# A change to a kernel

A Trainium2 kernel in raw Bass. Each change is traced through the code before it is run; then its result is given, and at the end why.

## The inputs

From the reference program:

~~~python
D_MODEL = 1024
BATCH = 1
SEQ = 256
DEPTH = 2
CTX_LEN = 256
GRID_W = 64
DIFF_HEADS = 4
DIFF_HD = 64
DIFF_VD = 2 * DIFF_HD
MLA_HEADS = 8
MLA_NOPE = 64
MLA_ROPE = 32
MLA_VD = 64
MLA_Q_RANK = 384
MLA_KV_RANK = 256
FOURIER_GROUPS = 4
FOURIER_GROUP_DIM = 128
N_BRANCHES = 3
D_FF = 2816
Q_BLOCK = 128
ROPE_BASE = 10000.0
RMS_EPS = 1e-6
N_MOD = 9
DIFF_Q_W = DIFF_HEADS * 2 * DIFF_HD
DIFF_V_W = DIFF_HEADS * DIFF_VD
FOURIER_W = FOURIER_GROUPS * FOURIER_GROUP_DIM
MLA_OUT_W = MLA_HEADS * MLA_VD
IN_SIZES = (DIFF_Q_W, DIFF_Q_W, DIFF_V_W, MLA_Q_RANK, MLA_KV_RANK, MLA_ROPE, FOURIER_W, N_BRANCHES * D_MODEL)
IN_WIDTH = sum(IN_SIZES)
kernel_name = 'hybrid_diff_mla_fourier_macaron_dit'
_drawn_inputs = setup_inputs
def setup_inputs(seed: int = 0) -> dict:
    key = jax.random.key(seed)
    ks = jax.random.split(key, 24)
    def nrm(k, shape, s):
        return jax.random.normal(k, shape, jnp.float32) * s
    def gain(k, shape):
        return 1.0 + 0.02 * jax.random.normal(k, shape, jnp.float32)
    return {
        'x': nrm(ks[0], (BATCH, SEQ, D_MODEL), 1.0),
        'c': nrm(ks[1], (BATCH, D_MODEL), 1.0),
        'ctx': nrm(ks[2], (BATCH, CTX_LEN, D_MODEL), 1.0),
        'c_ctx': nrm(ks[3], (D_MODEL,), 1.0),
        'ada_w': nrm(ks[4], (DEPTH, D_MODEL, N_MOD * D_MODEL), 0.5 * D_MODEL ** -0.5),
        'ada_b': nrm(ks[5], (DEPTH, N_MOD * D_MODEL), 0.02),
        'norm_g': gain(ks[6], (DEPTH, 3, D_MODEL)),
        'ffn_w_in': nrm(ks[7], (DEPTH, 2, D_MODEL, 2 * D_FF), D_MODEL ** -0.5),
        'ffn_w_out': nrm(ks[8], (DEPTH, 2, D_FF, D_MODEL), D_FF ** -0.5),
        'w_in': nrm(ks[9], (DEPTH, D_MODEL, IN_WIDTH), D_MODEL ** -0.5),
        'diff_lambda': nrm(ks[10], (DEPTH, 4, DIFF_HD), 0.1),
        'diff_subln_g': gain(ks[11], (DEPTH, DIFF_VD)),
        'mla_q_norm_g': gain(ks[12], (DEPTH, MLA_Q_RANK)),
        'mla_w_uq': nrm(ks[13], (DEPTH, MLA_Q_RANK, MLA_HEADS * (MLA_NOPE + MLA_ROPE)), MLA_Q_RANK ** -0.5),
        'mla_kv_norm_g': gain(ks[14], (DEPTH, MLA_KV_RANK)),
        'mla_w_ukv': nrm(ks[15], (DEPTH, MLA_KV_RANK, MLA_HEADS * (MLA_NOPE + MLA_VD)), MLA_KV_RANK ** -0.5),
        'w_branch_diff': nrm(ks[16], (DEPTH, DIFF_V_W, D_MODEL), DIFF_V_W ** -0.5),
        'w_branch_mla': nrm(ks[17], (DEPTH, MLA_OUT_W, D_MODEL), MLA_OUT_W ** -0.5),
        'w_branch_fourier': nrm(ks[18], (DEPTH, FOURIER_W, D_MODEL), FOURIER_W ** -0.5),
        'w_out': nrm(ks[19], (DEPTH, D_MODEL, D_MODEL), D_MODEL ** -0.5),
        'final_norm_g': gain(ks[20], (D_MODEL,)),
    }
def setup_inputs(seed=0):
    import zlib
    import numpy as np
    out = dict(_drawn_inputs(seed))
    spreads = {}
    factors = {'norm_g': 6.937,
     'diff_lambda': 8.0,
     'diff_subln_g': 8.0,
     'mla_q_norm_g': 8.0,
     'mla_w_uq': 2.765,
     'mla_kv_norm_g': 8.0,
     'final_norm_g': 2.957}
    for name, (base, spread) in spreads.items():
        noise = np.random.default_rng([zlib.crc32(name.encode()), seed]).standard_normal(out[name].shape)
        drawn = base * np.exp(spread * noise) if base else spread * noise
        out[name] = __import__('jax').numpy.asarray(drawn.astype(out[name].dtype))
    for name, factor in factors.items():
        out[name] = (out[name] * factor).astype(out[name].dtype)
    return out
~~~

## The kernel

This version passes the check below. Parts that the changes do not touch are left out, as marked.

~~~python
import math
from contextlib import ExitStack, nullcontext
import concourse.bass as bass
from concourse import mybir
import numpy as np
F32 = mybir.dt.float32
F32R = mybir.dt.float32r
ACT = mybir.ActivationFunctionType
ALU = mybir.AluOpType
AX_X = mybir.AxisListType.X
ds = bass.ds
P = 128
D_MODEL, SEQ, CTX_LEN, DEPTH, GRID_W = 1024, 256, 256, 2, 64
TOK = CTX_LEN + SEQ
DC = D_MODEL // P
# ... lines 16 to 33 left out
CTX, LAT = slice(0, CTX_LEN), slice(CTX_LEN, TOK)
# ... lines 35 to 47 left out
    def add(kind, n, w, job=True):
# ... lines 49 to 110 left out
def build(nc, A):
    M = MARKS
    with ExitStack() as ctx:
# ... lines 114 to 124 left out
        S = sb("scratch", [P, 8192])
        mods = sb("mods", [P, 2, DEPTH * MODT])
# ... lines 127 to 215 left out
        mods_ready = sem("mods_ready")
# ... lines 217 to 248 left out
        dve_chain = sem("dve_chain")
# ... lines 250 to 255 left out
        def width(both):
            return slice(0, TOK) if both else LAT
# ... lines 258 to 279 left out
            return out
        def loop(eng, n):
            return eng.Fori(0, n) if n > 1 else nullcontext(0)
        def item_list(l, heads):
            items, pairs = [], []
            for h in range(heads):
                for cols, nk in [(LAT, TOK)] + ([(CTX, CTX_LEN)] if l < DEPTH - 1 else []):
                    for t in range(2):
                        items.append((h, len(pairs), t, cols.start + t * P, nk))
                    pairs.append((h, cols, nk))
            return items, pairs
        def mla_extras(l, t):
            per = 2 * len(item_list(l, 1)[0])
            i, s = divmod(t, per)
            head = 2 * i + 2 if s == per // 2 else 2 * i + 3 if s == per - 1 else None
            halves = [(i + 1, p) for p in range(4) if s == per * p // 8 and i + 1 < MLA_HEADS // 2]
            return (head if head is not None and head < MLA_HEADS else None), halves
        def head_squares(h):
            return SC[:, 512 * h:512 * (h + 1)]
        @block.sync
        def _(sp):
            at = {k: 0 for k in KINDS}
            W = (1024, 1024)
# ... lines 303 to 309 stand in the diff
                        seen[kind] += 1
                        slot = u % RAW
                        if u >= RAW:
                            sp.wait_ge(split_ready, 2 * (u - RAW) + 2 + i * (2 * len(body)))
                        src = A[kind][nth] if n == 1 else \
                            A[kind][ds(i * per[kind] + nth, 1)].rearrange("a p n -> p (a n)")
                        if w[0] == w[1]:
                            dst = raw[:, slot, :, 0:w[0]]
                            src = src.rearrange("p (h n) -> p h n", h=2)
                        else:
                            dst = raw[:, slot].rearrange("p h n -> p (h n)")[:, 0:w[0] + w[1]]
                        sp.dma_start(dst, src).then_inc(raw_loaded[slot], 16)
                for k in per:
                    at[k] += per[k] * n
            sp.dma_start(vec[:], A["vec"]).then_inc(c_loaded, 16)
            sp.dma_start(adab[:], A["ada_b"]).then_inc(c_loaded, 16)
            load_units(0, [("ada", W)] * 2)
            sp.dma_start(x[:, :, CTX], A["ctxT"]).then_inc(x_loaded, 16)
            sp.dma_start(x[:, :, LAT], A["xT"]).then_inc(x_loaded, 16)
            load_units(2, [("ada", W)] * 2)
            for dst, src in ((gains[:], A["norm_g"]),
                             (gfin[:], A["final_g"]), (gsub[:], A["sub_g"]), (gq[:], A["q_g"]),
                             (gkv[:], A["kv_g"]), (rope_d[:], A["rope_d"]), (rope_m[:], A["rope_m"]),
                             (SD[:, 0:512], A["lam"])):
                sp.dma_start(dst, src).then_inc(consts_loaded, 16)
# ... lines 335 to 344 left out
            for l in range(DEPTH):
# ... lines 346 to 348 left out
                for e in phase_end:
                    sp.wait_ge(phase_end[e], WALLS * l + 1)
                sp.dma_start(ROT_D, A["rot_d"]).then_inc(tables_loaded, 16)
# ... lines 352 to 354 left out
                for e in phase_end:
                    sp.wait_ge(phase_end[e], WALLS * l + 6)
                sp.dma_start(SD[:, 0:1280], A["dft"]).then_inc(tables_loaded, 16)
# ... lines 358 to 360 left out
            sp.wait_ge(y_ready, Y_TOTAL)
            sp.dma_start(A["out"], out_y).then_inc(out_stored, 16)
            sp.wait_ge(out_stored, 16)
        @block.tensor
        def _(pe):
# ... lines 366 to 377 left out
            def wtile(u, h, k, n=P):
                cols = slice(k * n, (k + 1) * n)
# ... lines 380 to 385 left out
            def ada_unit(u, un, a, i=0, per=0):
                if un == 0:
                    pe.wait_ge(ada_staged, a + i)
                for h in range(2):
                    half(u, h, i, per)
                    for kk in range(4):
                        c = cz[:, 4 * h + kk, 4:76] if un == 0 else cz[:, 4 * h + kk, 0:72]
                        cols = slice(256 * kk, 256 * kk + 256)
# ... lines 394 to 437 left out
                    u += 2
                c0 = done["chunk"]
                x_norm(l, k)
                if m["ada"]:
                    ada_turn(m["a"])
                cols = width(l < DEPTH - 1 or k == 0)
                pair_free(q)
                pair_free(q + 1)
                for h in range(2):
                    half(u, h)
                    half(u + 1, h)
                for c in range(DC):
                    pe.wait_ge(ylo_ready, FREE_NX + c0 + c + 1)
                    for j in range(2):
                        for h in range(2):
                            ins = product(ps[:, 2 * ((q + j) % 2) + h, cols], wtile(u + j, h, c), xnh[:, c, cols],
                                          xnl[:, c, cols], c == 0, c == DC - 1)
                            if c == DC - 1:
                                ins.then_inc(half_used, 1)
            def ffn(l, k):
                both = l < DEPTH - 1 or k == 0
                cols = width(both)
# ... lines 460 to 466 stand in the diff
                                if kind == "ada":
                                    ada_unit(u, p // 2, a0, i, per)
                                    continue
                                b = pair_free(q0 + j, i, jobs)
                                for h in range(2):
                                    half(u, h, i, per)
                                    feature_tile(u, h, ps[:, b + h, cols], 0, DC, True, True, xnh, xnl, cols
                                                 ).then_inc(half_used, 1)
                                j += 1
                            if a0 is not None:
# ... lines 477 to 483 stand in the diff
                            for h in range(2):
                                half(u, h, i, 4)
                                for kk in range(nf // 2):
                                    c = h * (nf // 2) + kk
                                    if c == nf - 1:
                                        pe.wait_ge(h_ready, FREE + m["f"])
                                    ins = product(ps[:, b, cols], wtile(u, h, kk), hh[:, c, cols], hl[:, c, cols],
                                                  c == 0, c == nf - 1)
                                ins.then_inc(half_used, 1)
            def proj(u, q, cols0, cols1=None):
                b = pair_free(q)
                for h, cols in ((0, cols0), (1, cols1 or cols0)):
                    half(u, h)
                    feature_tile(u, h, ps[:, b + h, cols], 0, DC, True, True, xnh, xnl, cols).then_inc(half_used, 1)
            def proj_tokens(u, q, k, hi, lo, then=None):
                b = pair_free(q)
                half(u, 0)
                half(u, 1)
                for t in range(TOK // P):
                    rows = slice(t * P, (t + 1) * P)
                    out = ps[:, b + t // 2, (t % 2) * 256:(t % 2) * 256 + 256]
                    for h in range(2):
                        for kk in range(k // 2):
                            c = h * (k // 2) + kk
                            w = slice(kk * 256, kk * 256 + 256)
# ... lines 509 to 535 left out
            def diff_attention(l):
# ... lines 537 to 552 left out
                for t in range(len(items) + 3):
# ... lines 554 to 557 left out
                    if t >= 3 and items[t - 3][2] == 1:
                        h, g, _, _, nk = items[t - 3]
                        outputs(a0 + t - 3, g0 + g, nk, slice(0, P), slice(h * P, (h + 1) * P))
# ... lines 561 to 563 left out
            def mla_half(l, i, p):
# ... lines 565 to 569 left out
                else:
                    b, cols, k, hi, lo = pair_free(q + 1), slice(0, TOK), KVC, CKh, CKl
                half(u + p // 2, h)
                feature_tile(u + p // 2, h, ps[:, b + h, cols], 0, k, True, True, hi, lo, cols).then_inc(half_used, 1)
            def mla_attention(l):
# ... lines 575 to 590 left out
                for t in range(len(items) + 3):
# ... lines 592 to 595 left out
                    if t >= 3 and items[t - 3][2] == 1:
                        h, g, _, _, nk = items[t - 3]
                        outputs(a0 + t - 3, g0 + g, nk, slice(64 * (h % 2), 64 * (h % 2) + 64),
                                slice(h * MLA_VD, (h + 1) * MLA_VD))
# ... lines 600 to 642 left out
            for l in range(DEPTH):
# ... lines 644 to 650 left out
                for j in range(2):
                    proj(u + j, q + j, slice(0, TOK))
# ... lines 653 to 661 left out
                    proj_tokens(u + 2 + j, q + 2 + j, DC, xnh, xnl, lambda t: rotation(4 * j + t))
                phase_wall(pe, "pe", walls)
                diff_attention(l)
                phase_wall(pe, "pe", walls)
                pe.wait_ge(part_lo, PARTS * l + 5)
                norm([(head_squares(h), width(both), 1) for h in range(DIFF_HEADS)])
                phase_wall(pe, "pe", walls)
                m = M[("latent", l)]
                u, q = m["u"], m["q"]
                proj(u, q, width(both))
                proj(u + 1, q + 1, width(both), slice(0, TOK))
                proj(u + 2, q + 2, slice(0, TOK))
                pe.wait_ge(part_lo, PARTS * l + 6)
                norm([(SB[:, 0:512], width(both), QC), (SB[:, 512:1024], slice(0, TOK), KVC)])
                phase_wall(pe, "pe", walls)
                pe.wait_ge(ylo_ready, FREE_NX + done["chunk"])
                m = M[("mla", l)]
                for j in range(2):
                    proj_tokens(m["u"] + j, m["q"] + j, KVC, CKh, CKl)
                mla_attention(l)
                phase_wall(pe, "pe", walls)
                fourier(l)
                phase_wall(pe, "pe", walls)
# ... lines 685 to 691 stand in the diff
                        half(u, 0, i, 12)
                        feature_tile(u, 0, ps[:, b, cols], 0, DC, True, True, xnh, xnl, cols).then_inc(half_used, 1)
                        half(u, 1, i, 12)
                        feature_tile(u, 1, ps[:, b + 1, cols], 0, 4, True, True, yh, yl, cols).then_inc(half_used, 1)
                m = M[("wout", l)]
                pair_free(m["q"])
                pair_free(m["q"] + 1)
                for c in range(DC):
                    pe.wait_ge(ylo_ready, FREE_NX + done["chunk"] + c + 1)
                    for j in range(2):
                        u, h = m["u"] + j, c // 4
                        if c % 4 == 0:
                            half(u, h)
                        ins = product(ps[:, 2 * ((m["q"] + j) % 2), cols], wtile(u, h, c % 4), xnh[:, c, cols],
                                      xnl[:, c, cols], c == 0, c == DC - 1)
                        if c % 4 == 3 and (j == 0 or h):
                            ins.then_inc(half_used, 1 + j)
                done["chunk"] += DC
                for j in range(2, DC):
                    u = m["u"] + j
                    b = pair_free(m["q"] + j)
                    for h in range(2):
# ... lines 714 to 721 left out
        def _(act):
# ... lines 723 to 739 left out
            def used(u, h, i=0, per=0):
                act.wait_ge(half_used, 2 * u + h + 1 + i * (2 * per))
            def ada_stage(u, a, i=0, per=0):
                used(u, 1, i, per)
                act.wait_ge(ada_turned, a + i)
                nc.scalar.copy(ada_rows[:], ps[0:72, B_ADA, 0:256]).then_inc(ada_staged, 1)
            def square(d, cols, b, m, i=0):
                act.wait_ge(acc_ready, FREE + d - 1 + i)
                nc.scalar.activation(sq[:, b, cols], x[:, m, cols], ACT.Square).then_inc(sq_ready, 1)
            def sqrt_table():
                act.wait_ge(rstd_ready, done["norm"])
                link(nc.scalar.activation(spare[:], eps[:], ACT.Sqrt))
            def norm(groups, chunks, tmp=None, ahead_=False):
                if not ahead_:
                    sqrt_table()
                done["norm"] += 1
                act.wait_ge(stat_done, done["norm"])
                k = 0
                for n, (cols, dim) in enumerate(groups):
                    nt_ = (cols.stop - cols.start) // P
                    ins = nc.scalar.activation(sd[:, k:k + nt_], ps[:, B_ST, 2 * k:2 * (k + nt_):2], ACT.Sqrt,
                                               bias=eps[:], scale=1.0 / dim)
# ... lines 762 to 768 stand in the diff
                else:
                    for b, dst, cols in chunks:
                        round_chunk(b, dst, cols, 0, tmp)
                        done["y"] += 1
            def round_chunk(b, dst, cols, c, y):
                act.wait_ge(y_ready, done["y"] + 1 + c)
                nc.scalar.copy(dst[:, cols], y[:, b, cols]).then_inc(yhi_ready, 1)
            def x_norm(l, k):
                both = l < DEPTH - 1 or k < 2
                cols = width(both)
                act.wait_ge(half_used, 2 * M[("pre", l, k)]["u"])
                norm([(cols, D_MODEL)], lambda c, j: (j, xnh[:, ds(c, 1), :].rearrange("p a n -> p (a n)"), cols),
                     ahead_=True)
            def norm_and_pair(l, k):
                m = M[("pre", l, k)]
                sqrt_table()
                if m["ada"]:
                    round_unit(m["u"] + 2)
                    round_unit(m["u"] + 3)
                    ada_stage(m["u"] + 1, m["a"])
                x_norm(l, k)
            def hidden(u, q, f, fl, cols, i=0, per=0, jobs=0, n=1):
                b = f % 2
                round_half(u + 2, 0, i, per, n)
                used(u, 0, i, per)
                act.wait_ge(psum_free, FREE + q - 1 + i * jobs)
                nc.scalar.activation(sil[:, b, cols], ps[:, 2 * (q % 2), cols], ACT.Silu).then_inc(silu_ready, 1)
                round_half(u + 2, 1, i, per, n)
                act.wait_ge(psum_free, FREE + q + 1 + i * jobs)
                nc.scalar.copy(tile(hh, i * jobs + fl)[:, cols], ht[:, b, cols]).then_inc(hhi_ready, 1)
            def ffn(l, k):
                both = l < DEPTH - 1 or k == 0
                cols = width(both)
                pre = M[("pre", l, 2 * k)]
                for j in range(2):
                    hidden(pre["u"] + 2 * pre["ada"] + j, pre["q"] + j, pre["f"] + j, j, cols)
                for part, nf in enumerate(F_HALVES):
# ... lines 806 to 812 stand in the diff
                                if kind == "ada":
                                    round_unit(u + 2, i, per, n)
                                    if p // 2:
                                        ada_stage(u, a0, i, per)
                                    continue
                                hidden(u, q0 + j, f0 + j, fl0 + j, cols, i, per, jobs, n)
                                j += 1
                    m = M[("down", l, k, part)]
                    down(m, cols, part == 1)
            def tile(t, c):
                return t[:, c, :] if isinstance(c, int) else t[:, ds(c, 1), :].rearrange("p a n -> p (a n)")
# ... lines 824 to 830 stand in the diff
                            if final:
                                act.wait_ge(psum_free, FREE + q + 1 + i * 4)
                                act.wait_ge(acc_ready, FREE + d - 1 + i * 4)
                                nc.scalar.activation(sq[:, j % 2, cols], tile(x, i * 4 + j)[:, cols], ACT.Square
                                                     ).then_inc(sq_ready, 1)
            def scores_exp(a, banks, dst, scale, nk):
                act.wait_ge(negmax_ready, a + 1)
                if a >= 2:
                    act.wait_ge(tr_done, a - 1)
                for m, bank in enumerate(banks):
                    ins = nc.scalar.activation(dst[m][:, 0:nk], ps[:, bank, 0:nk], ACT.Exp, bias=nm[:, a % 2, m:m + 1],
                                               scale=scale, accum_out=sm[:, a % 2, m:m + 1])
                ins.then_inc(exp_done, 1)
            def copy_transposed(a, g, t, nk):
                act.wait_ge(tr_done, a + 1)
                if g >= 2:
                    act.wait_ge(pv_done, g - 1)
                nc.scalar.copy(WT[:, g % 2, 0:nk // P, t * P:(t + 1) * P],
                               ps[:, B_TR, 0:nk].rearrange("p (k n) -> p k n", n=P)).then_inc(wt_ready, 1)
            def diff_q(l, h):
                cols = width(l < DEPTH - 1)
                if h >= 2:
                    act.wait_ge(qk_done, done["item"] + (h - 1) * len(item_list(l, 1)[0]))
# ... lines 854 to 922 left out
            for l in range(DEPTH):
# ... lines 924 to 945 left out
                norm([(cols, Q_RANK), (slice(0, TOK), KV_RANK)],
                     [(c % 4, CNh[:, c, :], cols) for c in range(QC)]
                     + [((QC + c) % 4, CKh[:, c, :], slice(0, TOK)) for c in range(KVC)], nx)
# ... lines 949 to 952 left out
                for j in range(2):
                    round_unit(u + 2 + j)
                mla_attention(l)
                phase_wall(act, "act", walls)
                for c in range(4):
                    nc.scalar.copy(YMh[:, c, cols], YM[:, c, cols]).then_inc(part_hi, 1)
                u = M[("four", l)]["u"]
                for j in range(2):
                    round_unit(u + 2 + j)
                k0 = done["four"]
                jobs = [(g, sc_) for g in range(FG) for sc_, _ in streams(both)]
                for t in range(len(jobs) + 1):
                    if t < len(jobs):
                        act.wait_ge(ab_done, k0 + t + 1)
                        if k0 + t >= 2:
                            act.wait_ge(yf_done, k0 + t - 1)
                        nc.scalar.copy(AB[:, t % 2].rearrange("p t n -> p (t n)"), ps[:, 4 + t % 2, :]
                                       ).then_inc(ab_ready, 1)
                    if t >= 1:
                        g, sc_ = jobs[t - 1]
                        act.wait_ge(yf_done, k0 + t)
                        nc.scalar.copy(YFh[:, g, sc_], ps[:, 6 + (t - 1) % 2, 0:SEQ]).then_inc(yf_hi, 1)
# ... lines 975 to 981 stand in the diff
                        used(u, 0, i, 12)
                        act.wait_ge(psum_free, FREE + q - 1 + i * 12)
                        nc.scalar.activation(sig[:, j % 2, cols], ps[:, 2 * (q % 2), cols], ACT.Sigmoid
                                             ).then_inc(sig_ready, 1)
                act.wait_ge(half_used, 2 * M[("wout", l)]["u"] - 1)
                for c in range(DC):
                    act.wait_ge(merge_ready, FREE + 2 * (m["g"] // NB + c + 1))
                    nc.scalar.copy(xnh[:, c, cols], MG[:, c, cols]).then_inc(yhi_ready, 1)
                down(M[("wout", l)], cols, True)
                norm_and_pair(l, 2)
                ffn(l, 1)
            norm([(LAT, D_MODEL)], [])
        @block.gpsimd
        def _(pool):
            walls, done = [0], dict(norm=0, chunk=0, chain=0)
            def link(ins):
                done["chain"] += 1
                ins.then_inc(pool_chain, 1)
                pool.wait_ge(pool_chain, done["chain"])
# ... lines 1001 to 1007 stand in the diff
                        nc.gpsimd.tensor_tensor(acc[:, cols], acc[:, cols], sq[:, j, cols], ALU.add
                                                ).then_inc(acc_ready, 1)
            def lo_chunk(c, dst, hi, cols, src):
                pool.wait_ge(yhi_ready, done["chunk"] + 1 + c)
                nc.gpsimd.tensor_tensor(dst[:, cols], src, hi[:, cols].bitcast(F32), ALU.subtract
                                        ).then_inc(ylo_ready, 1)
            def tile(t, c):
                return t[:, ds(c, 1), :].rearrange("p a n -> p (a n)")
# ... lines 1016 to 1022 stand in the diff
            nc.gpsimd.memset(ones[:], 1.0).then_inc(ylo_ready, FREE_NX)
            nc.gpsimd.memset(eps[:], RMS_EPS)
            link(nc.gpsimd.memset(ident[:], 0.0))
            nc.gpsimd.affine_select(out=ident[:], in_=ident[:], compare_op=ALU.not_equal, fill=1.0, base=0,
                                    pattern=[[-1, P]], channel_multiplier=1).then_inc(acc_ready, FREE)
            pool.wait_ge(acc_ready, FREE)
            sum_squares(0, slice(0, TOK))
            for l in range(DEPTH):
                both = l < DEPTH - 1
                cols = width(both)
                x_norm(True)
                sum_squares(M[("down", l, 0, 1)]["d"], slice(0, TOK))
                x_norm(True)
                phase_wall(pool, "pool", walls)
                nc.gpsimd.memset(QM[64:P, :, 0].bitcast(F32), 0.0)
                nc.gpsimd.memset(QM[0:64, :, 1].bitcast(F32), 0.0)
                phase_wall(pool, "pool", walls)
                phase_wall(pool, "pool", walls)
                done["norm"] += 1
                for h in range(DIFF_HEADS):
                    lo_chunk(0, YDl[:, h, :], YDh[:, h, :], cols, nx_d[:, h % 4, cols])
                    done["chunk"] += 1
                phase_wall(pool, "pool", walls)
                done["norm"] += 1
                for c in range(QC + KVC):
                    if c < QC:
                        lo_chunk(0, CNl[:, c, :], CNh[:, c, :], cols, nx[:, c % 4, cols])
                    else:
                        lo_chunk(0, CKl[:, c - QC, :], CKh[:, c - QC, :], slice(0, TOK), nx[:, c % 4, :])
# ... lines 1052 to 1060 left out
        def _(dve):
            walls, done = [0], dict(norm=0, group=0, chunk=0, item=0, pair=0, part=0, head=0, qhead=0, four=0,
                                    chain=0, rot=0, y=0)
            def link(ins):
                done["chain"] += 1
                ins.then_inc(dve_chain, 1)
                dve.wait_ge(dve_chain, done["chain"])
            def split_half(u, h, i=0, per=0, n=1):
                if u >= len(UNITS):
                    return
                w = ahead(u, per, n)[h]
                dve.wait_ge(hi_ready, 2 * u + h + 1 + i * (2 * per))
                nc.vector.tensor_tensor(wl[:, u % 2, h, 0:w], raw[:, u % RAW, h, 0:w],
                                        wh[:, u % 2, h, 0:w].bitcast(F32), ALU.subtract).then_inc(split_ready, 1)
            def split_unit(u, i=0, per=0, n=1):
                for h in range(2):
                    split_half(u, h, i, per, n)
            def used(u, h, i=0, per=0):
                dve.wait_ge(half_used, 2 * u + h + 1 + i * (2 * per))
            def tile(t, c):
                return t[:, c, :] if isinstance(c, int) else t[:, ds(c, 1), :].rearrange("p a n -> p (a n)")
            def ada_vectors(a, i=0):
                dve.wait_ge(ada_turned, a + 1 + i)
                dve.wait_ge(mods_ready, a + i)
                nc.vector.tensor_reduce(ada_sum[:].rearrange("p (c e) -> p c e", c=2),
                                        ps[:, B_T, 0:144].rearrange("p (c e z) -> p c e z", c=2, z=2)[:, :, 0:4, :],
                                        axis=AX_X, op=ALU.add).then_inc(ada_summed, 1)
                dve.wait_ge(ada_summed, a + 1 + i)
                t = slice(4 * a, 4 * a + 4) if isinstance(i, int) else ds(i * 4 + 4 * a, 4)
                out = mods[:, :, t].rearrange("p v (u c) -> p c u v", c=2)
                bias = adab[:, t].rearrange("p (u c) -> p c u", c=2)
                for v_ in range(2):
                    ins = nc.vector.tensor_tensor(out[:, :, :, v_],
                                                  ada_sum[:].rearrange("p (c u v) -> p c u v", c=2, u=2)[:, :, :, v_],
                                                  bias, ALU.add)
                ins.then_inc(mods_ready, 1)
            def norm(groups, tmp):
                done["norm"] += 1
                dve.wait_ge(std_ready, done["norm"])
                n = sum((cols.stop - cols.start) // P for cols, _ in groups)
                nc.vector.reciprocal(rs[:, 0:n], sd[:, 0:n]).then_inc(rstd_ready, 1)
                k = 0
                for cols, chunks in groups:
# ... lines 1104 to 1110 stand in the diff
                                if j:
                                    scaled(j - 1, i * 4 + j - 1, tmp, *chunks(i * 4 + j - 1))
                        done["chunk"] += DC
                        done["y"] += DC
                    else:
                        for c in range(len(chunks) + 1):
                            if c < len(chunks):
                                by_rstd((k + c) % 4, row, cols, c, tmp, *chunks[c])
                            if c:
                                scaled((k + c - 1) % 4, c - 1, tmp, *chunks[c - 1])
                        k += len(chunks)
                        done["chunk"] += len(chunks)
                        done["y"] += len(chunks)
                    done["group"] += 1
                    dve.drain().then_inc(rb_used, 1)
            def by_rstd(b, row, cols, c, tmp, src, by_stream, dst=None):
                if dst is None:
                    dve.wait_ge(ylo_ready, FREE_NX + done["chunk"] - 3 + c)
                nc.vector.tensor_tensor(tmp[:, b, cols], src[:, cols], row, ALU.mult).then_inc(nt_ready, 1)
            def scaled(b, c, tmp, src, by_stream, dst=None):
                dve.wait_ge(nt_ready, done["y"] + 1 + c)
                for st, scale, shift in by_stream:
                    out = tmp[:, b, st] if dst is None else dst
# ... lines 1134 to 1137 left out
                ins.then_inc(y_ready, 1)
            def norm_scale(l, k):
                both = l < DEPTH - 1 or k < 2
                t0 = l * MODT + 3 * k * DC
                dve.wait_ge(mods_ready, (t0 + 2 * DC) // 4)
                for _, s_ in streams(both):
                    link(nc.vector.tensor_scalar(amul[:, s_, :], mods[:, s_, t0 + DC:t0 + 2 * DC], 1.0, None, ALU.add))
                    link(nc.vector.tensor_tensor(amul[:, s_, :], amul[:, s_, :],
                                                 gains[:, (l * 3 + k) * DC:(l * 3 + k + 1) * DC], ALU.mult))
            def x_norm(l, k):
                both = l < DEPTH - 1 or k < 2
                t0 = l * MODT + 3 * k * DC
                def chunk(c):
                    return (tile(x, c), [(st, amul[:, s_, ds(c, 1)], mods[:, s_, ds(c + t0, 1)])
                                         for st, s_ in streams(both)])
                norm([(width(both), chunk)], nx)
            def gate(l, k, half_it, both):
                t0 = l * MODT + (3 * k + 2) * DC
                dve.wait_ge(mods_ready, (t0 + DC) // 4)
                for _, s_ in streams(both):
                    link(nc.vector.tensor_scalar(ghalf[:, s_, :], mods[:, s_, t0:t0 + DC], 0.5 if half_it else 1.0,
                                                 None, ALU.mult))
            def down(m, both):
# ... lines 1161 to 1167 stand in the diff
                            used(u, 1, i, 4)
                            c = i * 4 + j
                            for st, s_ in streams(both):
                                g = ghalf[:, s_, c:c + 1] if isinstance(c, int) else ghalf[:, s_, ds(c, 1)]
                                xt = tile(x, c)[:, st]
                                ins = nc.vector.scalar_tensor_tensor(out=xt, in0=ps[:, 2 * (q % 2), st], scalar=g,
                                                                     in1=xt, op0=ALU.mult, op1=ALU.add)
                            ins.then_inc(psum_free, 1)
                            split_half(u + 2, 1, i, 4, n)
            def norm_and_pair(l, k):
                m = M[("pre", l, k)]
                norm_scale(l, k)
                if m["ada"]:
                    split_unit(m["u"] + 2)
                    split_unit(m["u"] + 3)
                x_norm(l, k)
                if m["ada"]:
                    ada_vectors(m["a"])
            def hidden(u, q, f, fl, cols, i=0, per=0, jobs=0, n=1):
                b = f % 2
                split_half(u + 2, 0, i, per, n)
                dve.wait_ge(silu_ready, f + 1 + i * jobs)
                used(u, 1, i, per)
                dve.wait_ge(h_ready, FREE + f - 1 + i * jobs)
                nc.vector.tensor_tensor(ht[:, b, cols], sil[:, b, cols], ps[:, 2 * (q % 2) + 1, cols], ALU.mult
                                        ).then_inc(psum_free, 1)
                split_half(u + 2, 1, i, per, n)
                dve.wait_ge(hhi_ready, f + 1 + i * jobs)
                fl = i * jobs + fl
                nc.vector.tensor_tensor(tile(hl, fl)[:, cols], ht[:, b, cols], tile(hh, fl)[:, cols].bitcast(F32),
                                        ALU.subtract).then_inc(h_ready, 1)
            def ffn(l, k):
                both = l < DEPTH - 1 or k == 0
                cols = width(both)
                pre = M[("pre", l, 2 * k)]
                for j in range(2):
                    hidden(pre["u"] + 2 * pre["ada"] + j, pre["q"] + j, pre["f"] + j, j, cols)
                for part, nf in enumerate(F_HALVES):
# ... lines 1206 to 1212 stand in the diff
                                if kind == "ada":
                                    split_unit(u + 2, i, per, n)
                                    continue
                                hidden(u, q0 + j, f0 + j, fl0 + j, cols, i, per, jobs, n)
                                j += 1
                            if a0 is not None:
                                ada_vectors(a0, i)
                    if part == 0:
                        gate(l, 2 * k, True, both)
                    down(M[("down", l, k, part)], both)
            def evacuate(q, copies):
                for dst, src in copies[:-1]:
                    nc.vector.tensor_copy(dst, src)
                nc.vector.tensor_copy(*copies[-1]).then_inc(psum_free, 1)
            def values(u, q, col):
                used(u, 1)
                evacuate(q, [(Vt[:, 2 * b:2 * b + 2, col:col + 256],
                              ps[:, 2 * (q % 2) + b, :].rearrange("p (t n) -> p t n", t=2)) for b in range(2)])
            def rope(rows, src, rot, table, tmp, signal):
                done["rot"] += 1
                dve.wait_ge(rot_done, done["rot"])
                nc.vector.tensor_tensor(tmp, rot, table[rows, 1, :], ALU.mult)
# ... lines 1235 to 1262 left out
            def diff_q(l, h):
# ... lines 1264 to 1266 left out
                for m, rows in enumerate((slice(0, 64), slice(64, P))):
# ... lines 1268 to 1270 left out
            def diff_attention(l):
# ... lines 1272 to 1274 left out
                for t in range(len(items) + 3):
# ... lines 1276 to 1282 left out
                    if t >= 3 and items[t - 3][2] == 1:
                        h, g = items[t - 3][:2]
                        take_output(g0 + g, Qf[:, h, pairs[g][1]], slice(0, P))
# ... lines 1286 to 1311 left out
            def mla_attention(l):
# ... lines 1313 to 1319 left out
                for t in range(len(items) + 3):
# ... lines 1321 to 1327 left out
                    if t >= 3 and items[t - 3][2] == 1:
                        h, g = items[t - 3][:2]
                        rows = slice(64 * (h % 2), 64 * (h % 2) + 64)
# ... lines 1331 to 1370 left out
            for l in range(DEPTH):
# ... lines 1372 to 1379 left out
                for j in range(4):
                    split_unit(u + 2 + j)
                    used(u + j, 1)
                    c_, dst = (cols, Qf) if j < 2 else (slice(0, TOK), Kf)
                    evacuate(q + j, [(dst[:, 2 * (j % 2) + b, c_], ps[:, 2 * ((q + j) % 2) + b, c_]) for b in range(2)])
                for c in range(8):
                    src = (Qf if c < 4 else Kf)[:, c % 4, LAT]
                    rope(slice(0, P), src, ps[:, 4 + c % 2, 0:SEQ], rope_d, SD[:, 256 * (c % 2):256 * (c % 2) + 256],
# ... lines 1388 to 1409 left out
                for j in range(3):
# ... lines 1411 to 1413 left out
                    c0_, c1_ = (cols if j < 2 else slice(0, TOK)), (cols if j < 1 else slice(0, TOK))
# ... lines 1415 to 1426 left out
                norm([(cols, [(CQ[:, c, :], [(cols, gq[:, l * QC + c:l * QC + c + 1], None)])
                              for c in range(QC)]),
                      (slice(0, TOK), [(CQ[:, QC + c, :], [(slice(0, TOK), gkv[:, l * KVC + c:l * KVC + c + 1], None)])
# ... lines 1430 to 1437 left out
                m = M[("mla", l)]
                for j in range(2):
                    split_unit(m["u"] + 2 + j)
                    values(m["u"] + j, m["q"] + j, 256 * j)
                mla_attention(l)
                phase_wall(dve, "dve", walls)
                for c in range(4):
                    done["part"] += 1
                    dve.wait_ge(part_hi, done["part"])
                    nc.vector.tensor_tensor(YMl[:, c, cols], YM[:, c, cols], YMh[:, c, cols].bitcast(F32),
                                            ALU.subtract).then_inc(part_lo, 1)
                m = M[("four", l)]
                for j in range(2):
                    split_unit(m["u"] + 2 + j)
                    used(m["u"] + j, 1)
                    q = m["q"] + j
                    evacuate(q, [(Ff[:, 2 * j + b, cols], ps[:, 2 * (q % 2) + b, cols]) for b in range(2)])
                jobs = [(g, sc_) for g in range(FG) for sc_, _ in streams(both)]
                for t, (g, sc_) in enumerate(jobs):
                    done["four"] += 1
                    dve.wait_ge(yf_hi, done["four"])
                    nc.vector.tensor_tensor(YFl[:, g, sc_], ps[:, 6 + t % 2, 0:SEQ], YFh[:, g, sc_].bitcast(F32),
# ... lines 1460 to 1466 stand in the diff
                        n_add = 2 * (m["g"] // NB) + 2 * (j // NB) + i * 8
                        split_unit(u + 2, i, 12, 2)
                        dve.wait_ge(sig_ready, m["g"] + j + 1 + i * 12)
                        used(u, 1, i, 12)
                        s_, y_ = sig[:, j % 2, cols], ps[:, 2 * (q % 2) + 1, cols]
                        dst = tile(MG, mm)[:, cols]
                        if b == 0:
                            nc.vector.tensor_tensor(dst, s_, y_, ALU.mult).then_inc(psum_free, 1)
                        else:
                            dve.wait_ge(merge_ready, FREE + n_add)
                            nc.vector.tensor_tensor(prod[:, b - 1, cols], s_, y_, ALU.mult).then_inc(psum_free, 1)
                            dve.wait_ge(psum_free, FREE + q + 1 + i * 12)
                            dve.wait_ge(merge_ready, FREE + n_add + b - 1)
                            nc.vector.tensor_tensor(dst, dst, prod[:, b - 1, cols], ALU.add).then_inc(merge_ready, 1)
                for c in range(DC):
                    done["chunk"] += 1
                    dve.wait_ge(yhi_ready, done["chunk"])
                    nc.vector.tensor_tensor(xnl[:, c, cols], MG[:, c, cols], xnh[:, c, cols].bitcast(F32),
                                            ALU.subtract).then_inc(ylo_ready, 1)
                gate(l, 1, False, both)
                down(M[("wout", l)], both)
                norm_and_pair(l, 2)
# ... lines 1489 to 1578 left out
    I = {k: _np.asarray(v_) for k, v_ in inputs.items()}
# ... lines 1580 to 1598 left out
~~~

## The check

Each version is built for the chip and then run in the instruction-level simulator with its race detector on. The run must end, and the outputs must be finite and agree with the reference within bounds. A version can fail by a data race, a semaphore race, a deadlock, NaN or inf, wrong values, a read of memory that it has not written, or a refusal by the build. The simulator fills memory that was never written with NaN and refuses most reads of bytes that still belong to an earlier tile.

## Change 1, to the kernel above

~~~diff
--- before.py
+++ after.py
@@ -303,7 +303,7 @@
             def load_units(u0, body, n=1):
                 per = {k: sum(b[0] == k for b in body) for k, _ in body}
                 assert n == 1 or (len(body) % RAW == 0 and u0 >= RAW)
-                with loop(sp, n) as i:
+                for i in range(n):
                     seen = dict.fromkeys(per, 0)
                     for j, (kind, w) in enumerate(body):
                         u, nth = u0 + j, at[kind] + seen[kind]
@@ -460,7 +460,7 @@
                 for part, nf in enumerate(F_HALVES):
                     for u0, q0, f0, a0, body, n in up_runs(l, k, part):
                         per, jobs = len(body), body.count("up")
-                        with loop(pe, n) as i:
+                        for i in range(n):
                             j = 0
                             for p, kind in enumerate(body):
                                 u = u0 + p
@@ -477,7 +477,7 @@
                                 ada_turn(a0, i)
                     m = M[("down", l, k, part)]
                     pe.wait_ge(h_ready, FREE + m["f"] - 1)
-                    with loop(pe, DC // 4) as i:
+                    for i in range(DC // 4):
                         for j in range(4):
                             u = m["u"] + j
                             b = pair_free(m["q"] + j, i, 4)
@@ -685,7 +685,7 @@
                 m = M[("merge", l)]
                 cols = width(both)
                 ys = ((YDh, YDl), (YMh, YMl), (YFh, YFl))
-                with loop(pe, 2) as i:
+                for i in range(2):
                     for j in range(12):
                         u, (yh, yl) = m["u"] + j, ys[j % NB]
                         b = pair_free(m["q"] + j, i, 12)
@@ -762,7 +762,7 @@
                     k += nt_
                 ins.then_inc(std_ready, 1)
                 if callable(chunks):
-                    with act.Fori(0, DC // 4) as i:
+                    for i in range(DC // 4):
                         for j in range(4):
                             round_chunk(*chunks(i * 4 + j, j), i * 4 + j, nx)
                     done["y"] += DC
@@ -806,7 +806,7 @@
                     for u0, q0, f0, a0, body, n in up_runs(l, k, part):
                         per, jobs = len(body), body.count("up")
                         fl0 = f0 - (pre["f"] if part == 0 else M[("up", l, k, part)]["f"])
-                        with loop(act, n) as i:
+                        for i in range(n):
                             j = 0
                             for p, kind in enumerate(body):
                                 u = u0 + p
@@ -824,7 +824,7 @@
             def down(m, cols, final):
                 end = m["u"] + DC >= len(UNITS)
                 for first, n in ([(0, 1), (4, 1)] if end else [(0, DC // 4)]):
-                    with loop(act, n) as i:
+                    for i in range(n):
                         for j in range(first, first + 4):
                             u, q, d = m["u"] + j, m["q"] + j, m["d"] + j
                             round_unit(u + 2, i, 4, n)
@@ -975,7 +975,7 @@
                 done["four"] += len(jobs)
                 phase_wall(act, "act", walls)
                 m = M[("merge", l)]
-                with loop(act, 2) as i:
+                for i in range(2):
                     for j in range(12):
                         u, q = m["u"] + j, m["q"] + j
                         round_unit(u + 2, i, 12, 2)
@@ -1001,7 +1001,7 @@
             def sum_squares(d, cols, n=DC):
                 pool.wait_ge(stat_done, done["norm"])
                 link(nc.gpsimd.memset(acc, 0.0))
-                with pool.Fori(0, DC // 2) as i:
+                for i in range(DC // 2):
                     for j in range(2):
                         pool.wait_ge(sq_ready, d + j + 1 + i * 2)
                         pool.wait_ge(acc_ready, FREE + d + j + i * 2)
@@ -1016,7 +1016,7 @@
             def x_norm(both):
                 cols = width(both)
                 done["norm"] += 1
-                with pool.Fori(0, DC // 4) as i:
+                for i in range(DC // 4):
                     for j in range(4):
                         lo_chunk(i * 4 + j, tile(xnl, i * 4 + j), tile(xnh, i * 4 + j), cols, nx[:, j, cols])
                 done["chunk"] += DC
@@ -1104,7 +1104,7 @@
                     dve.wait_ge(rb_ready, done["group"] + 1)
                     row = ps[:, (B_RB, B_ADA)[done["group"] % 2], cols]
                     if callable(chunks):
-                        with dve.Fori(0, DC // 4) as i:
+                        for i in range(DC // 4):
                             for j in range(5):
                                 if j < 4:
                                     by_rstd(j, row, cols, i * 4 + j, tmp, *chunks(i * 4 + j))
@@ -1161,7 +1161,7 @@
                 dve.wait_ge(psum_free, FREE + m["q"])
                 end = m["u"] + DC >= len(UNITS)
                 for first, n in ([(0, 1), (4, 1)] if end else [(0, DC // 4)]):
-                    with loop(dve, n) as i:
+                    for i in range(n):
                         for j in range(first, first + 4):
                             u, q = m["u"] + j, m["q"] + j
                             split_half(u + 2, 0, i, 4, n)
@@ -1206,7 +1206,7 @@
                     for u0, q0, f0, a0, body, n in up_runs(l, k, part):
                         per, jobs = len(body), body.count("up")
                         fl0 = f0 - (pre["f"] if part == 0 else M[("up", l, k, part)]["f"])
-                        with loop(dve, n) as i:
+                        for i in range(n):
                             j = 0
                             for p, kind in enumerate(body):
                                 u = u0 + p
@@ -1460,7 +1460,7 @@
                                             ALU.subtract).then_inc(yf_ready, 1)
                 phase_wall(dve, "dve", walls)
                 m = M[("merge", l)]
-                with loop(dve, 2) as i:
+                for i in range(2):
                     for j in range(12):
                         u, q, b = m["u"] + j, m["q"] + j, j % NB
                         mm = i * 4 + j // NB
~~~

### Trace

1. Hunks in order.
 - sync `load_units`: `loop(sp, n)` becomes `range(n)`; raw slots, `raw_loaded`, `split_ready`, DRAM index `i * per[kind] + nth`.
 - tensor `ffn` up runs: `ada_unit`, `pair_free`, `half_used`, `ada_turn(a0, i)`.
 - tensor down: `range(DC // 4)`, 2 trips; PSUM pairs, `hh`, `hl`.
 - tensor merge: 2 trips of 12 units.
 - scalar `norm` with callable chunks: 2 trips of 4, `xnh`, `nx`, `yhi_ready`.
 - scalar `ffn`, `down`, merge: `sil`, `hh`, `sq`, `sig`, `ada_rows`.
 - gpsimd `sum_squares` (4 trips of 2) and `x_norm` (2 of 4): `acc`, `xnl`.
 - vector `norm`, `down`, `ffn`, merge: `nx`, `x`, `hl`, `MG`, `mods`, `ada_sum`, with `mods_ready`, `ada_summed`, `psum_free`, `h_ready`.
 In every hunk `i` turns from a loop register value into a Python int.

2. Loads. `seen = dict.fromkeys(per, 0)` stands inside the loop, so it is reset on each trip. Trip 0 reads `A[kind][nth]` through `ds(0 + nth, 1)`, trip 1 through `ds(per[kind] + nth, 1)`. The slot is `u % RAW` with `u = u0 + j`; since `len(body) % RAW == 0` the true unit on trip i has the same slot. The wait adds `i * (2 * len(body))`, right for an int. `at[k] += per[k] * n` comes after the loop. The addresses and waits match the looped form.

3. Tensor down. With `i` = 0, j = 0..3 the units are `m["u"]+0..3`; with `i` = 1 `half(u, h, i, 4)` and `pair_free(m["q"] + j, i, 4)` get an offset of 4. Bank parity `q % 2` is unchanged because 4 is even. The body of `half` is left out. The printed vector counterpart, `used`, waits for `2*u+h+1+i*(2*per)`, pure arithmetic. Merge steps by 12 units, also even. `hh[:, c, cols]` there does not depend on `i`. Nothing printed changes.

4. Do the tile helpers survive an int? Vector and scalar: `t[:, c, :] if isinstance(c, int) else t[:, ds(c, 1), :].rearrange(...)`. At trip 1, j = 2 of a norm, c = 6 gives `x[:, 6, :]`, the same bytes and shape [P, TOK] as the ds form. Gpsimd keeps `ds(c, 1)` with c = 0..7, whose length is 1 for an int as well. The scalars `amul[:, s_, ds(c, 1)]` and `mods[:, s_, ds(c + t0, 1)]` remain [P, 1]. In `down`, `ghalf[:, s_, c:c + 1]` uses c = 4..7 on the second trip. Here the int branch uses the whole index, including the part from `i`.

5. `sum_squares`: the trips wait `sq_ready` at d+1, d+2, then d+3, d+4, up to d+8; `acc_ready` waits rise alongside from `FREE + d` to `FREE + d + 7`. Each addition increments `acc_ready` once and waits for the preceding one. The chain holds unrolled.

6. Vector norm: trip 0 runs `by_rstd` for c = 0..3 and `scaled` for 0..3; trip 1 has 4..7. `done["chunk"] += DC` and `done["y"] += DC` follow the loop, so both bases are constant within it, and the `c` argument carries the progress: waits for `ylo_ready` at `FREE_NX + done["chunk"] - 3 + c` and `nt_ready` at `done["y"] + 1 + c`. No double counting arises.

7. `hidden`: the waits use `f + 1 + i * jobs` and `q - 1 + i * jobs`, and the destination index is `i * jobs + fl`. Vector does `fl = i * jobs + fl` locally, once per call, so nothing accumulates across trips. Buffer `b = f % 2` comes from the base f, as it did in the looped form. No change.

8. `ada_vectors(a0, i)` in the vector up runs. The waits are `dve.wait_ge(ada_turned, a + 1 + i)` and `dve.wait_ge(mods_ready, a + i)`, correct for each trip. The destination is `t = slice(4 * a, 4 * a + 4) if isinstance(i, int) else ds(i * 4 + 4 * a, 4)`. Does the int branch include `i`? It does not. Formerly an int `i` meant 0 only: either the default, or `nullcontext(0)` for n = 1. Now trip 1 is also an int.
 By hand with a0 = a:
 - trip 0 writes mods tiles 4a..4a+3;
 - trip 1 should write 4a+4..4a+7 but writes 4a..4a+3 again, with `adab` of the same wrong tiles;
 - the last trip n-1 likewise.
 Afterwards tiles 4a+4 to 4a+4n-1 have not been written by this run.

9. Is there a run with n > 1 and an `a0`? `up_runs` and the schedule are left out. There are `DEPTH * MODT` tiles; with `N_MOD` = 9 and DC = 8 that is 72 per layer, 144 in all, hence 36 turns of 4 tiles. The first four ada units printed amount to two turns, and `norm_and_pair` makes one turn per call. Most turns therefore belong to the up runs, where `ada_unit(u, p // 2, a0, i, per)` and `ada_turn(a0, i)` step one turn per trip. The `ds(i * 4 + 4 * a, 4)` branch has no use except for these runs. Multi-trip ada runs are strongly indicated, though their exact a0 and n cannot be read.

10. Does something else catch the missing tiles, such as a hang or race? `ins.then_inc(mods_ready, 1)` still fires once per trip, so `dve.wait_ge(mods_ready, (t0 + DC) // 4)` in `gate` and `(t0 + 2 * DC) // 4` in `norm_scale` pass. The repeated writes to 4a..4a+3 are all on the vector engine. Each waits for the previous one through `mods_ready`, and trip 1's write of `ada_sum` comes after trip 0's additions completed. The `mods` reads printed are also vector reads behind those counts. No race or deadlock is produced.

11. First use of the missing tiles. In layer 0, `gate(0, 0, True, both)` reads tiles 16..23 (turns 4 and 5), and the following `norm_scale` for k = 1 reads 32..39 (turns 8 and 9), with shifts 24..31. Whichever lie at trip 1 or later of a run are unwritten SBUF, filled with NaN in the simulator; no printed line clears `mods`. If that read is not itself refused, `tensor_scalar` carries NaN into `ghalf` or `amul`. `scalar_tensor_tensor` would then put it into `x`, or `scaled` would put it into `nx` and the matmuls. Nothing on that route masks NaN, so the output would receive it if no read on the way is refused.

12. Would it be finite instead? Only if the skipped tiles held earlier values. `mods` is a dedicated tensor from `sb("mods", ...)`, and each tile has a single intended writer, so finite leftovers are unlikely.

13. Merge and scalar hunks, briefly: `sig[:, j % 2]`, `n_add = ... + i * 8`, `mm = i * 4 + j // NB` and the `used(u, 1, i, 12)` waits are arithmetic in `i` and give the same numbers. `ada_stage` uses `a + i` only in its wait and copies from a fixed bank.

14. Weighing. All hunks but one keep addresses and counts. The vector up run drops `i` from the `mods` slice, on every schedule, with all waits still satisfied. The forecast is that NaN from unwritten modulation columns appears in the computation; being reported as an unwritten read is the near alternative, wrong finite values a distant one.

Verdict before the run: it produces NaN or inf (chance of passing: 4 in 100).

### Result

The version failed with a data race.

~~~text
RaceCondition: Single-core race (core 0)
READ(mods) without proper synchronization with prior op WRITE(mods) which is DVE instruction #166, but this READ is only synchronized with DVE instructions through #164.
Prior Instruction I-18679 : DVE TensorTensor out=[dt.float32@mods_set+164:[[288, 128], [1, 2], [2, 2]]] in=[dt.float32@ada_sum_set+1:[[8, 128], [2, 4]], dt.float32@ada_bias_set+20:[[144, 128], [1, 2], [2, 2]]] op=AluOpType.add  update:S[mods_ready]++1
Current Instruction I-18681 : DVE TensorScalarPtr wait:S[mods_ready]>=6 out=[dt.float32@gate_half_set+8:[[16, 128], [1, 8]]] in=[dt.float32@mods_set+160:[[288, 128], [1, 8]], 0.5] op0=AluOpType.mult reverse0=False op1=AluOpType.bypass reverse1=False apply_transpose=False is_tensor_scalar_addr=False is_scalar_tensor_tensor=False is_tensor_tensor_scan=False negate_second_output=False  update:S[dve_chain]++1
~~~

## Trying a fix

Step 8 found it. The WRITE at `mods_set+164` (144 + 20, bias `+20`) is a repeat of tiles 20..23, which the READ `mods_set+160` covers. The READ's `mods_ready>=6` counts only the first write, so step 10 missed the race. The int slice must include `i`.

~~~diff
--- before.py
+++ after.py
@@ -1087,5 +1087,5 @@
                                         axis=AX_X, op=ALU.add).then_inc(ada_summed, 1)
                 dve.wait_ge(ada_summed, a + 1 + i)
-                t = slice(4 * a, 4 * a + 4) if isinstance(i, int) else ds(i * 4 + 4 * a, 4)
+                t = slice(4 * (a + i), 4 * (a + i) + 4) if isinstance(i, int) else ds(i * 4 + 4 * a, 4)
                 out = mods[:, :, t].rearrange("p v (u c) -> p c u v", c=2)
                 bias = adab[:, t].rearrange("p (u c) -> p c u", c=2)
~~~

With `i` in the slice, turn a + i writes its own four tiles of `mods` and reads the matching bias, so the sixth count again covers tiles 20..23 and later turns write elsewhere. Calls with the default `i` keep their slice, and no count changes. The other printed `isinstance` tests use the whole index. The remaining risk is a left-out helper that treats an int trip index as zero, or a limit on the longer unrolled program. Chance of passing: 88 in 100.

The patched version passed the check.

The patched version passed, so with the whole index in the slice the flagged overlap is gone; it was not run on a chip. The patch cures the fault: each turn fills its own tiles of `mods`, and no wait is added or loosened. All the unrolled loops stay, and nothing is given up. The `ds` branch no longer serves any printed call. No run tested a hunk of the change alone.

## Why change 1 failed

A wait for at least a count does not order a write that follows the increments it counted, unless that write is ordered otherwise. Before the change a multi-trip run took the `ds` branch, so its later trips wrote tiles outside this read.

By the code, a chip would be harmed whatever the timing: the rewrite puts another turn's sums into tiles 20..23, and later tiles are never filled.

The trace in hindsight. Step 10 closed the race question with "The `mods` reads printed are also vector reads behind those counts". It checked that the writes were ordered with each other, not that the reader's threshold covered the last rewrite.

The printed code bounds this. The first `norm_scale` waits for `(0 + 2 * DC) // 4` = 4, so turns 0 to 3 come before its reads. The tiles of the gate, 16..23, belong to turns 4 and 5, so a multi-trip run that begins at turn 5 has its last rewrite still open when `gate` reads. Any rewrite before the last is ordered, because the next trip waits for its increment with `dve.wait_ge(mods_ready, a + i)`.

Step 9 says that `norm_and_pair` makes one turn per call; the printed code makes one only where `m["ada"]` is set.

For step 11 the message supplies the start of one run: with `a` = 5, trip 0 filled tiles 20..23, and that run's missing tiles begin at 24. Harm from them is likely, but no run showed it, because the race came first. The patched version lacks that second harm too, since its slice includes `i`.

To carry over. When a runtime loop is unrolled in Python, check every `isinstance(i, int)` branch for a dropped `i`. If trips then rewrite the same bytes, check that each reader behind the loop is ordered after the last rewrite, not just the first, by a threshold that counts its increment, by some other wait or by an explicit drain.
